# A change to a kernel

A Trainium2 kernel in raw Bass. Each change is traced through the code before it is run; then its result is given, and at the end why.

## The inputs

From the reference program:

~~~python
D_MODEL = 1024
BATCH = 1
SEQ = 1024
DEPTH = 1
DEC_BATCH = 8
DEC_SEQ = 4
PAST_LEN = 512
PAGE_SIZE = 128
CONV_W = D_MODEL // 4
POOL_W = D_MODEL // 4
N_HEADS = 8
HEAD_DIM = (D_MODEL - CONV_W - POOL_W) // N_HEADS
NSA_W = N_HEADS * HEAD_DIM
KV_HEADS = 2
GQA_GROUP = N_HEADS // KV_HEADS
KV_W = KV_HEADS * HEAD_DIM
CONV_WIDTH = 31
CONV_BUF = CONV_WIDTH - 1
POOL_WINDOWS = (2, 4, 8, 16)
POOL_GROUP_W = POOL_W // len(POOL_WINDOWS)
POOL_BUF = max(POOL_WINDOWS) - 1
CMP_STRIDE = 16
CMP_BLOCK = 2 * CMP_STRIDE
SLC_BLOCK = 64
SLC_TOPK = 16
WINDOW = 512
Q_BLOCK = 128
NUM_BUCKETS = 32
MAX_DISTANCE = 128
D_FF = -(-(8 * D_MODEL) // (3 * 256)) * 256
EPS = 1e-6
NEG = -1e30
FORCE = 1e4
OFF_POOL = 2 * CONV_W
OFF_Q = OFF_POOL + POOL_W
OFF_KV = OFF_Q + NSA_W
OFF_GATE = OFF_KV + 6 * KV_W
IN_W = OFF_GATE + 3 * N_HEADS
kernel_name = 'hybrid_conv_pool_nsa_decoder_step'
~~~

The reference program's inputs, by name, type and shape:

~~~text
x_prompt: float32 [1, 1024, 1024]
x_sample: float32 [8, 4, 1024]
cache_cmp_kv: float32 [1, 40, 128, 2, 2, 64]
cache_slc_kv: float32 [1, 40, 128, 2, 2, 64]
cache_win_kv: float32 [1, 8, 512, 2, 2, 64]
state_conv: float32 [1, 8, 30, 256]
state_pool: float32 [1, 8, 15, 256]
page_table: int32 [8, 4]
rel_bias: float32 [32, 8]
norm1: float32 [1, 1024]
w_in: float32 [1, 1024, 2072]
conv_dw: float32 [1, 31, 256]
conv_b: float32 [1, 256]
conv_ln_g: float32 [1, 256]
conv_ln_b: float32 [1, 256]
pool_w: float32 [1, 4, 64, 64]
pool_scale: float32 [1, 256]
cmp_pe_k: float32 [1, 32, 64]
cmp_wk: float32 [1, 32, 64, 64]
cmp_pe_v: float32 [1, 32, 64]
cmp_wv: float32 [1, 32, 64, 64]
w_out: float32 [1, 1024, 1024]
norm2: float32 [1, 1024]
w_gu: float32 [1, 1024, 5632]
w_down: float32 [1, 2816, 1024]
final_norm: float32 [1024]
~~~

## The kernel

This version passes the check below. Parts that the changes do not touch are left out, as marked.

~~~python
import math
from contextlib import ExitStack
import numpy as np
import concourse.bass as bass
from concourse import mybir
F32 = mybir.dt.float32
F32R = mybir.dt.float32r
I32 = mybir.dt.int32
ALU = mybir.AluOpType
ACT = mybir.ActivationFunctionType
AX = mybir.AxisListType.X
P = 128
D = 1024
T = 1024
NB, NS = 8, 4
TS = NB * NS
TT = T + TS
NT = T // P
KD = D // P
PAST, PAGE = 512, 128
NPG = PAST // PAGE
CONV_W, POOL_W, NH, HD, KVH = 256, 256, 8, 64, 2
GQ = NH // KVH
CW, CB = 31, 30
PB = 15
# ... lines 26 to 30 left out
KF = DFF // P
EPS, NEG = 1e-6, -1e30
OFF_POOL, OFF_Q = 2 * CONV_W, 2 * CONV_W + POOL_W
OFF_KV = OFF_Q + NH * HD
KVC = 6 * KVH * HD
KVG = KVC + 3 * NH
IN_W = OFF_KV + KVG
NCH = TT // 3
GE, UE = CB + NS, PB + NS
# ... lines 40 to 42 left out
FT = 2
NF = KF // FT
NLOOP = (NF - 3) // 2
WB = KD
WGU, WDN = 2 * FT, KD
# ... lines 48 to 50 left out
C_ID, C_OH, C_MN, C_MW, C_MC = 0, 128, 416, 480, 484
C_GM, C_VA, C_IW, C_FX, C_SEL, C_END = 612, 636, 637, 639, 669, 925
CMPN = 15
KC_L = NB * PAST + TT
KC_N = KC_L // STRIDE - 1
# ... lines 56 to 100 left out
def tile_rows(i):
    return P if i < NT else TS
SJOBS = [(G, br) for G in range(2) for br in range(3)]
NSJ = len(SJOBS)
# ... lines 105 to 108 left out
    cols = [(c, min(P, w - c)) for c in range(0, w, P)]
    return [cols[k:k + 4] for k in range(0, len(cols), 4)]
BOTH = 2
ORDER = [(0, 1), (0, 2), (BOTH, 0), (1, 1), (1, 2)]
# ... lines 113 to 138 left out
JOBS = [x for _, _, jobs, _ in steps() for x in jobs]
JOB = {x: k for k, x in enumerate(JOBS)}
NJ = len(JOBS)
LASTJOB = {n: k for k, (n, _) in enumerate(JOBS)}
def score_places():
    places, last, at = [], [0] * 4, 0
# ... lines 145 to 157 left out
U_Q, U_K, U_V, U_G = 6, 10, 14, 16
# ... lines 159 to 166 left out
            keys += [("P", j, k) for k in range(len(s_groups(j)))]
# ... lines 168 to 194 left out
def build(nc, A, out):
    ctx = ExitStack()
    with ctx:
        def sem(name):
            return ctx.enter_context(nc.semaphore(name))
        def at(name, shape, offset, dt=F32):
            return nc.alloc_sbuf_tensor_at(name, shape, dt, offset=offset)
# ... lines 202 to 205 left out
        bank = [t[:, 512 * k:512 * k + 512] for t in (psA, psB, psC, psD) for k in range(2)]
        scores = [psA, psB]
        cpk = at("cpk", [P, C_END], 16512)
        avg = at("avg", [P, P], 20224)
        featT = at("featT", [P, KD, TT], 20736)
        gB = at("gB", [P, D], 54528)
        small = at("small", [P, 64], 58624)
        nmax = at("nmax", [P, 4], 58880)
        mhalf, epsc = small[:, 0:1], small[:, 1:2]
        stat, ms, rstd = small[:, 2:11], small[:, 11:20], small[:, 20:29]
# ... lines 216 to 220 left out
        ident = cpk[:, C_ID:C_ID + P]
        M_Q, M_K, M_C, M_Z, M_S, M_L = 58912, 75808, 84256, 92704, 121376, 125952
# ... lines 223 to 303 left out
                wide[:, pj - 2, b, :].rearrange("p (n c) -> p n c", n=NPG)
        fH = at("fH", [P, KD, TT], M_Q, F32R)
        fL = at("fL", [P, KD, TT], M_Z, F32R)
# ... lines 307 to 323 stand in the diff
            "tri_in table_mm table_ev stab_mm stab_ev fvec_ev fvec_out btab_in tsel_done prep "
            "sq_done ms_done rstd_done xn_done turn_x evac_xa evac_xd state_turn state_ev "
            "z_mm zH_done zL_done sig_done glu_done uq_ev kv_ev kvt_mm kvt_a kvt_d perm_done valid_done last_out "
            "dve pool pairsum pool_d conv_done mean_mm yc_done sq2_done var_mm std_done norm_done silu_in lin_done "
# ... lines 328 to 340 stand in the diff
            if key in DRAINED_D:
                eng.wait_ge(s["turn_drain_d"], DRAINED_D[key])
            else:
                eng.wait_ge(s["turn_drain"], DRAINED_A[key])
        def z_order(m):
            return (1, 2, 0) if m == U_V + 1 else (0, 1, 2)
# ... lines 347 to 358 left out
        def ffn_order(eng, gu, dn):
            gu(0, WB)
            gu(1, WB + WGU)
            at = WB + 2 * WGU
            with eng.Fori(0, NLOOP) as t:
                for x in range(2):
                    w = t * (2 * (WGU + WDN)) + (at + (WGU + WDN) * x)
                    dn(t * 2 + x, w)
                    gu(t * 2 + (x + 2), w + WDN)
            f = 2 * NLOOP
            at += f * (WGU + WDN)
            dn(f, at)
            gu(f + 2, at + WDN)
            dn(f + 1, at + WDN + WGU)
            dn(f + 2, at + 2 * WDN + WGU)
        @block.sync
        def _(sp):
            def load_x(dst, i):
                n = tile_rows(i)
                src = A["x_prompt"][0, P * i:P * i + P, :] if i < NT else A["x_sample"].rearrange("b t d -> (b t) d")
                return sp.dma_start(dst[0:n, :], src)
# ... lines 380 to 458 left out
            def load_pages(pj):
# ... lines 460 to 462 left out
                for b in range(4):
# ... lines 464 to 470 left out
                    else:
                        sp.dma_start(slot[:, :, :], A["cache_win_kv"][0, 4 * G + b].rearrange(
# ... lines 473 to 478 left out
            sp.wait_ge(s["score_mm"], NSJ + NJ)
            def raw(w, par):
# ... lines 481 to 492 stand in the diff
                             ).then_inc(s[f"raw_in{m % 2}"], 16)
                for g in range(KVH):
# ... lines 495 to 500 stand in the diff
                for x in range(2 * FT):
                    c = (x % 2) * DFF + P * (x // 2)
                    sp.dma_start(raw(w + x, x % 2), w_gu[:, :, bass.ds(f * (FT * P) + c, P)]).then_inc(s[f"raw_in{x % 2}"], 48)
            def load_dn(f, w):
                for m in range(KD):
# ... lines 506 to 518 stand in the diff
        @block.tensor
        def _(pe):
            def turn_tile(dst, src, n):
                return pe.transpose(dst, src, ident[0:n, 0:n])
            def turn_norm(xs, done, filled, eva, evd, between):
                for i in range(NT + 1):
                    n = tile_rows(i)
                    pe.wait_ge(s[done], i + 1)
                    if i >= 2:
                        pe.wait_ge(s[eva], i - 1)
                        pe.wait_ge(s[evd], i - 1)
                    for k in range(KD):
                        b = bank[4 + 2 * (i % 2) + k // 4]
                        mm = turn_tile(b[:, P * (k % 4):P * (k % 4) + n], xs[i % 2][0:n, P * k:P * k + P], n)
                    mm.then_inc(s[filled], 1)
                    between(i)
            def tables():
# ... lines 536 to 538 left out
                for c in range(CMPN):
                    at = -(CBLK - 1) - STRIDE * (c - 8) - DLO
                    mm = pe.matmul(bank[1][:, NH * c:NH * c + NH], distt[:, at:at + P], rbias, start=True, stop=True)
                mm.then_inc(s["table_mm"], 1)
            def states():
# ... lines 544 to 550 left out
                for c in range(2):
                    mm = turn_tile(bank[7][:, 120 * c:120 * c + 120], stin[0:120, 2, P * c:P * c + P], 120)
                mm.then_inc(s["state_turn"], 1)
# ... lines 554 to 558 left out
            def z_chunk(m, n):
                c0, w = chunks[n]
                if n == 0 and m == U_V + 1:
                    pe.wait_ge(s["std_done"], 1)
                for k in range(KD):
                    for wt, mv in ((zH, xH), (zH, xL), (zL, xH)):
                        mm = pe.matmul(bank[3 * (m % 2) + n][:, 0:w], wt[:, m % 2, k, :], mv[:, k, c0:c0 + w],
# ... lines 566 to 754 left out
            def p_score(n, r):
# ... lines 756 to 761 left out
                else:
# ... lines 763 to 767 left out
                    for c in range(0, w, half_w):
                        cols = slice(k0 + c, k0 + c + half_w)
                        pe.matmul(sc[:, c:c + half_w], qS[:, g, r, :], kH[:, br - 1, g, cols], start=True, stop=False)
                        mm = pe.matmul(sc[:, c:c + half_w], qS[:, g, r, :], kL[:, br - 1, g, cols], start=False, stop=True)
                mm.then_inc(s["score_mm"], 1)
            def p_values(n, x):
# ... lines 774 to 777 left out
                if br == 0:
                    mm = pe.matmul(o, vcBD, pt, start=False, stop=False)
                else:
                    first = x == 0 and (g, br) == ORDER[0]
                    if first and i == 0:
                        pe.wait_ge(s["v_pad"], 4)
                    elif first:
                        pe.wait_ge(s["o_ev"], i)
                    kt = x if br == 1 else i + 1 - g_width(n) // P + x
                    vc = 256 * br + P * g
                    mm = pe.matmul(o, kvtok[:, kt, vc:vc + P], pt, start=first,
                                   stop=((g, br) == ORDER[-1] and x == len(g_tiles(n)) - 1))
                mm.then_inc(s["probT_used"], 1)
# ... lines 791 to 806 left out
            def unit_chunk(par, nk, mH, mL, n, ready):
                at, cw = chunks[n]
                for k in range(nk):
                    ready(n, k)
                    for wt, mv in ((wH, mH), (wH, mL), (wL, mH)):
                        mm = pe.matmul(bank[3 * par + n][:, 0:cw], wt[:, par, k, :], mv[:, k, at:at + cw],
                                       start=(k == 0 and mv is mH and wt is wH), stop=(k == nk - 1 and wt is wL))
                if n == 2:
                    mm.then_inc(s["unit_mm"], 1)
            def unit(w, par, nk, mH, mL, free, ready=lambda n, k: None):
                pe.wait_ge(s["wL_done"], w + 1)
# ... lines 818 to 865 stand in the diff
                last = not isinstance(f, int) or f < NF - 1
                pe.wait_ge(s["aL_done"], (f + 1) * (3 * FT))
                par = dn_par[0] % 2
                dn_par[0] += 1
                for m in range(KD):
                    if m >= 2 or not last:
                        D_ = f * KD + (m - 2)
# ... lines 873 to 889 stand in the diff
                sc_.wait_ge(s[f"z_in{m % 3}"], 32 * (m // 3 + 1))
                if m >= 2:
                    sc_.wait_ge(s["z_mm"], 3 * (m - 1))
                w = P if m < U_G else 3 * NH
                sc_.copy(zH[:, m % 2, :, 0:w], zraw[:, m % 3, :, 0:w]).then_inc(s["zH_done"], 1)
            def evac_x(p):
                n = tile_rows(p)
                sc_.wait_ge(s["turn_x"], p + 1)
                for hf in range(2):
# ... lines 899 to 916 left out
            for m in range(NU):
# ... lines 918 to 920 left out
                for x, n in enumerate(z_order(m)):
                    c0, w = chunks[n]
# ... lines 923 to 936 left out
                    elif m < U_G:
                        if m == U_V and n == 0:
                            sc_.wait_ge(s["fvec_out"], 16)
                        dst = (keysC, keysT, valsT)[(m - U_K) // 2][:, (m - U_K) % 2]
# ... lines 941 to 1054 left out
            def p_exp(n, r):
# ... lines 1056 to 1073 left out
                sc_.activation(prob(n, r)[:, 0:w], p_scores(n, r)[:, 0:w], ACT.Exp,
                               bias=nmax[:, job % 4:job % 4 + 1], scale=-1.0, accum_out=psums[q % 4][:, r:r + 1]).then_inc(s["exp_done"], 1)
            def out_tile(i):
                sc_.wait_ge(s["probT_used"], OUT_AFTER[i] + 1)
                sc_.copy(featT[:, 4:8, P * i:P * i + P], bank[6].rearrange("p (r t) -> p r t", r=GQ)
                         ).then_inc(s["o_ev"], 1)
            def round_w(w, par, nk):
                sc_.wait_ge(s[f"raw_in{par}"], half(w, par) * 48 + 48)
                if not (isinstance(w, int) and w < 2):
                    sc_.wait_ge(s["unit_mm"], w - 1)
                sc_.copy(wH[:, par, 0:nk, :], wraw[:, par, 0:nk, :]).then_inc(s["wH_done"], 1)
            late_exp = []
            for _, _, jobs, tiles in steps():
# ... lines 1087 to 1089 left out
                for n, x in tiles:
# ... lines 1091 to 1098 left out
                    else:
                        nturn[0] += 1
                    for o, last in OUT_AFTER.items():
# ... lines 1102 to 1115 stand in the diff
                    sc_.wait_ge(s["o_ev"], NT)
                sc_.copy(fH[:, k, :], featT[:, k, :]).then_inc(s["mixH_done"], 1)
# ... lines 1118 to 1141 stand in the diff
                for x in range(2 * FT):
# ... lines 1143 to 1154 stand in the diff
                            sc_.copy(aH[:, par, x // 2, at:at + cw], hid[:, n, :]).then_inc(s["aH_done"], 1)
            def dn(f, w):
                for m in range(KD):
                    if m < KD - 1:
                        round_w(w + (m + 1), (m + 1) % 2, FT)
                    elif not isinstance(f, int) or f < NF - 3 + 1:
                        round_w(w + KD, 0, KD)
                    elif f < NF - 1:
# ... lines 1163 to 1171 stand in the diff
            def link(op):
                chain[0] += 1
                op.then_inc(s["dve"], 1)
                dve.wait_ge(s["dve"], chain[0])
            dve.memset(mhalf, -0.5)
            dve.memset(epsc, EPS)
            dve.memset(avg[:, :], 1.0 / CONV_W)
            dve.memset(rbias[32:33, :], 1.0).then_inc(s["prep"], 1)
            def tables():
                dve.wait_ge(s["table_mm"], 1)
                dve.tensor_scalar(fvec, bank[0][0:NH, 0:BAND], -1.0, None, ALU.mult).then_inc(s["fvec_ev"], 1)
# ... lines 1183 to 1194 left out
            def states():
                dve.wait_ge(s["state_turn"], 1)
                for c in range(2):
                    for k in range(2):
                        dst = smp(glu[:, c, :], CB + T, GE, 0, CB)[:, 4 * k:4 * k + 4]
# ... lines 1200 to 1206 left out
            def norm(xs, outs, sq_, ms_, rs_, xn_, filled, evd, gain, base, free, between=lambda i: None, ahead=0):
                for i in range(-ahead, NT + 3):
                    a = i + ahead
                    if a <= NT:
                        dve.wait_ge(s[sq_], base + a + 1)
                        n = tile_rows(a)
                        dve.tensor_scalar(ms[0:n, a:a + 1], stat[0:n, a:a + 1], 1.0 / D, EPS, ALU.mult, ALU.add
                                          ).then_inc(s[ms_], 1)
                    if i < 0:
                        continue
                    n = tile_rows(i)
                    if i >= 2 and filled:
                        p, n1 = i - 2, tile_rows(i - 2)
                        dve.wait_ge(s[filled], p + 1)
                        if callable(evd):
                            evd(p)
                        else:
                            dve.tensor_copy(featT[:, 4:8, P * p:P * p + n1],
                                            bank[5 + 2 * (p % 2)].rearrange("p (k t) -> p k t", k=4)[:, :, 0:n1]
                                            ).then_inc(s[evd], 1)
                    if i <= NT:
                        dve.wait_ge(s[rs_], base + i + 1)
                        if i == 0:
                            dve.wait_ge(s[gain], 16)
                        free(i)
                        dve.scalar_tensor_tensor(out=outs[i % len(outs)][0:n, :], in0=xs(i)[0:n, :], scalar=rstd[0:n, i:i + 1],
                                                 in1=gB[0:n, :], op0=ALU.mult, op1=ALU.mult).then_inc(s[xn_], 1)
                    between(i)
# ... lines 1235 to 1242 left out
            def rest_z(m):
                dve.wait_ge(s["zH_done"], m + 1)
                w = P if m < U_G else 3 * NH
                dve.tensor_tensor(zL[:, m % 2, :, 0:w], zraw[:, m % 3, :, 0:w], zH[:, m % 2, :, 0:w].bitcast(F32), ALU.subtract
                                  ).then_inc(s["zL_done"], 1)
# ... lines 1248 to 1303 left out
            for x, (c, k) in enumerate(taps):
                if x % 6 == 5 and nextz <= U_V:
                    rest_z(nextz)
                    nextz += 1
                    if nextz in (10, 12):
                        pooled(nextz // 2 - 5)
                tap(c, k)
# ... lines 1311 to 1316 stand in the diff
                    y, b, o = ybuf[:, c, c0:c0 + w], bank[(6, 7, 3)[n]][:, 0:w], yc[:, c, c0:c0 + w]
                    if c0 == T:
                        y = smp(ybuf[:, c, :], CB + T, GE, 0, NS)
# ... lines 1320 to 1326 stand in the diff
            for c in range(2):
                dve.tensor_tensor(yc[:, c, :], yc[:, c, :], ystd, ALU.mult).then_inc(s["norm_done"], 1)
            rest_z(U_G)
            for i in range(NT + 1):
                n = tile_rows(i)
                dve.wait_ge(s["kvt_mm"], i + 1)
                dve.tensor_copy(kvtok[0:n, i, 4 * P:KVG], bank[6 + i % 2][0:n, 0:2 * P + 3 * NH]).then_inc(s["kvt_d"], 1)
            for kv, dst in ((0, ckT), (1, cvT)):
# ... lines 1335 to 1444 left out
            def group_weights(n):
# ... lines 1446 to 1448 left out
                dve.wait_ge(s["exp_done"], NSJ + LASTJOB[n] + 1)
                if q >= 4:
                    dve.wait_ge(s["scaled"], GQ * (q - 3))
                dve.reciprocal(rc, psums[q % 4]).then_inc(s["sum_read"], 1)
                dve.wait_ge(s["sum_read"], q + 1)
                c = KVC + NH * br + GQ * g
                dve.tensor_tensor(rc, rc, kvtok[:, i, c:c + GQ], ALU.mult).then_inc(s["rec_done"], 1)
                dve.wait_ge(s["rec_done"], q + 1)
            def weigh_head(n, r):
                p = prob(n, r)[:, 0:g_width(n)]
                dve.tensor_scalar(p, p, precs[DENSE[n] % 4][:, r:r + 1], None, ALU.mult).then_inc(s["scaled"], 1)
# ... lines 1460 to 1464 left out
            def link2(op):
                chain[0] += 1
                op.then_inc(s["dve"], 1)
                dve.wait_ge(s["dve"], chain[0])
            def rest_w(w, par, nk):
                dve.wait_ge(s["wH_done"], w + 1)
                dve.tensor_tensor(wL[:, par, 0:nk, :], wraw[:, par, 0:nk, :], wH[:, par, 0:nk, :].bitcast(F32), ALU.subtract
                                  ).then_inc(s["wL_done"], 1)
            for q, r, jobs, tiles in steps():
# ... lines 1474 to 1483 left out
                if r == 3 and rider(q) is not None:
                    c_scale(rider(q))
                for n, x in tiles:
                    if ("t", n, x) in DRAINED_D:
# ... lines 1488 to 1526 stand in the diff
                for x in range(2 * FT):
# ... lines 1528 to 1539 stand in the diff
                            n = y - 1
                            at, cw = chunks[n]
                            dve.wait_ge(s["aH_done"], F * 3 + (n + 1))
                            dve.tensor_tensor(aL[:, par, x // 2, at:at + cw], hid[:, n, :],
                                              aH[:, par, x // 2, at:at + cw].bitcast(F32), ALU.subtract).then_inc(s["aL_done"], 1)
            def dn(f, w):
                for m in range(KD):
                    if m < KD - 1:
                        rest_w(w + (m + 1), (m + 1) % 2, FT)
                    elif not isinstance(f, int) or f < NF - 3 + 1:
                        rest_w(w + KD, 0, KD)
# ... lines 1551 to 1557 stand in the diff
                        y = yT[:, m, at:at + cw]
# ... lines 1559 to 1569 stand in the diff
            def store(dst, src_):
                nst[0] += 1
                pool.dma_start(dst, src_).then_inc(s["stores"], 16)
# ... lines 1573 to 1577 left out
            def rstds(ms_, rs_, base):
                pool.wait_ge(s["prep"], 1)
                for i in range(NT + 1):
                    n = tile_rows(i)
                    pool.wait_ge(s[ms_], base + i + 1)
                    pool.tensor_tensor(rstd[0:n, i:i + 1], ms[0:n, i:i + 1], mhalf[0:n, :], ALU.pow).then_inc(s[rs_], 1)
# ... lines 1584 to 1595 left out
            pool.dma_start(scratch.ap(), fvec[:, None, :].to_broadcast([NH, P, BAND])).then_inc(s["fvec_out"], 16)
# ... lines 1597 to 1670 left out
            def in_turn(op):
                count[0] += 1
                op.then_inc(s["pool"], 1)
                pool.wait_ge(s["pool"], count[0])
            def split_keys(i):
                cols = slice(P * i, P * i + P)
# ... lines 1677 to 1686 left out
                pool.engine_nop().then_inc(s["k_split"], 1)
            def split_queries(i, g):
                gp, other = slice(HD * g, HD * g + HD), slice(HD * (1 - g), HD * (1 - g) + HD)
                q = qT[gp, :, P * i:P * i + P]
                if i:
                    pool.wait_ge(s["score_mm"], NSJ + LASTJOB[GROUPS.index((i - 1, g, 2))] + 1)
                in_turn(pool.tensor_copy(qS[gp, g, :, :], q))
                in_turn(pool.tensor_tensor(qS[other, g, :, :], q, qS[gp, g, :, :].bitcast(F32), ALU.subtract))
                pool.engine_nop().then_inc(s["q_split"], 1)
# ... lines 1696 to 1698 left out
            for n, (i, g, br) in enumerate(GROUPS):
                if g == 0 and br == 1 and i + 1 < NT:
                    pool.wait_ge(s["score_mm"], NSJ + LASTJOB[n] + 1)
                if (g, br) == (0, 1) and i + 1 < NT:
                    split_keys(i + 1)
                elif (g, br) == (0, 2):
                    if i + 1 < NT:
# ... lines 1706 to 1716 stand in the diff
_INS = ["x_prompt", "x_sample", "cache_cmp_kv", "cache_slc_kv", "cache_win_kv", "state_conv", "state_pool",
        "page_table", "rel_bias", "norm1", "w_in", "conv_dw", "conv_b", "conv_ln_g", "conv_ln_b", "pool_w",
        "pool_scale", "cmp_pe_k", "cmp_wk", "cmp_pe_v", "cmp_wv", "w_out", "norm2", "w_gu", "w_down", "final_norm"]
_KVR = KVH * HD * 2
_OUTS = [("y_prompt", (1, T, D), None), ("y_sample", (NB, NS, D), None),
         ("new_cmp_prompt", (T, _KVR), (1, 1, T, 2, KVH, HD)), ("new_slc_prompt", (T, _KVR), (1, 1, T, 2, KVH, HD)),
         ("new_win_prompt", (WINDOW, _KVR), (1, 1, WINDOW, 2, KVH, HD)),
         ("new_conv_prompt", (CB, CONV_W), (1, 1, CB, CONV_W)), ("new_pool_prompt", (PB, POOL_W), (1, 1, PB, POOL_W)),
         ("new_cmp_sample", (TS, _KVR), (1, NB, NS, 2, KVH, HD)), ("new_slc_sample", (TS, _KVR), (1, NB, NS, 2, KVH, HD)),
# ... lines 1726 to 1728 left out
def kernel(**inputs):
# ... lines 1730 to 1734 left out
    feed, A = {}, {}
    for n, a in arrays.items():
        feed[f"in_{n}"] = a
        A[n] = nc.dram_tensor(f"in_{n}", a.shape, mybir.dt.from_np(a.dtype), kind="ExternalInput").ap()
# ... lines 1739 to 1742 left out
~~~

## The check

Each version is built for the chip and then run in the instruction-level simulator with its race detector on. The run must end, and the outputs must be finite and agree with the reference within bounds. A version can fail by a data race, a semaphore race, a deadlock, NaN or inf, wrong values, a read of memory that it has not written, or a refusal by the build. The simulator fills memory that was never written with NaN and refuses most reads of bytes that still belong to an earlier tile.

## Change 1, to the kernel above

~~~diff
--- before.py
+++ after.py
@@ -307,17 +307,21 @@
         wraw = at("wraw", [P, 2, KD, P], 126496)
         wH = at("wH", [P, 2, KD, P], 134688, F32R)
         wL = at("wL", [P, 2, KD, P], 142880, F32R)
-        xt = at("xt", [P, NT + 1, D], 151072)
-        hid = at("hid", [P, 3, NCH], 187936)
-        backT = at("backT", [P, 2, TT], 192160)
-        xn2 = at("xn2", [P, 2, D], 200608)
-        aH = at("aH", [P, 2, FT, TT], 192160, F32R)
-        aL = at("aL", [P, 2, FT, TT], 209056, F32R)
+        xs = [at("xs0", [P, NT + 1, P], 151072), at("xs1", [P, NT + 1, P], 223264)]
+        gH = at("gH", [P, KD, TT], 155680, F32R)
+        gL = at("gL", [P, KD, TT], 189472, F32R)
+        accA = at("accA", [P, 768], 17024)
+        accB = at("accB", [P, TT - 768], 227872)
+        sqs = at("sqs", [P, 2, 384], 54528)
+        gain2 = at("gain2", [P, KD], 57600)
+        rstdB = at("rstdB", [P, TT], 58912)
+        hid = at("hid", [P, 3, NCH], 63136)
+        aH = at("aH", [P, 2, FT, TT], 67360, F32R)
+        aL = at("aL", [P, 2, FT, TT], 84256, F32R)
         yT = featT
-        yflat2 = yT[:, :, :].rearrange("p k t -> p (k t)")
-        yo = [yflat2[:, D * i:D * i + D] for i in range(NT)] + [hid[:, :, :].rearrange("p a b -> p (a b)")[:, 0:D]]
-        aH_sq = yT[:, 0, 0:D]
-        sqb = wraw[:, 1].rearrange("p k n -> p (k n)")
+        xo = at("xo", [P, NT + 1, D], 151072)
+        accf = at("accf", [P, (NT + 1) * P], 189472)
+        sqt = at("sqt", [P, 2, TT], 194080)
         scratch = nc.dram_tensor("bias_scratch", [NH, P, BAND], F32, kind="Internal")
         names = (
             "const_in pack_in table_in table4_in gain_in x_in0 x_in1 x_in2 x_in3 x_in4 x_in5 x_in6 x_in7 x_in8 state_in z_in0 z_in1 z_in2 chan_in poolw_in "
@@ -328,13 +332,17 @@
             "mix_done pool_mm newcols_done last_turn last_ev stores pzero "
             "late_zero turn_fill turn_drain page_in0 page_in1 page_in2 page_in3 cmpw_in0 cmpw_in1 cmpw_in2 cmpw_used cmp_ev posr_in "
             "gate_mm gate_ev qbd_done score_mm score_in exp_done sum_read cmp_scaled turn_drain_d probT_used keys_used out_done rec_done scaled o_ev v_pad k_split q_split prob_zero "
-            "x2_in mixH_done mixL_done raw_in0 raw_in1 wH_done wL_done unit_mm back_ev back_turn x_add "
-            "sq3 ms3 rstd3 xn3 turn3 evac3a evac3d silu_done hid_done aH_done aL_done y_add gain2_in gain3_in "
-            "y_done y_out").split()
+            "x2_in0 x2_in1 x_pad mixH_done mixL_done raw_in0 raw_in1 wH_done wL_done unit_mm third_mm out_ev rest_ev "
+            "acc_done moment_mm sd_done inv_done t_done silu_done up_scaled hid_done aH_done aL_done y_add gain2_in gain3_in "
+            "back_turn x_add sq_y accf_done sum_turn ms3 rstd3 y_done_d y_done_a y_out").split()
         s = {n: sem(n) for n in names}
         cpage = [sem(f"cmp_page{b}") for b in range(NB)]
         block = ctx.enter_context(nc.Block())
         chunks = [(NCH * n, NCH) for n in range(3)]
+        tchunks = [(0, 384), (384, 384), (768, TT - 768)]
+        def acc(n):
+            at, w = tchunks[n]
+            return accA[:, at:at + w] if n < 2 else accB[:, :]
         lnchunks = [(0, 512), (512, 512), (T, TS)]
         POOL_BANKS = ((3, 4, 5), (6, 7, 0))
         def wait_drained(eng, key):
@@ -481,12 +489,21 @@
                 if not (isinstance(w, int) and w < 2):
                     sp.wait_ge(s["wL_done"], w - 1)
                 return wraw[:, par]
+            def load_xs(m):
+                cols = slice(P * m, P * m + P)
+                if m < 2:
+                    sp.wait_ge(s["x_pad"], m + 1)
+                else:
+                    sp.wait_ge(s["unit_mm"], m - 1)
+                sp.dma_start(xs[m % 2][:, 0:NT, :], A["x_prompt"][0, :, cols].rearrange("(i p) n -> p i n", p=P)
+                             ).then_inc(s[f"x2_in{m % 2}"], 16)
+                sp.dma_start(xs[m % 2][0:TS, NT, :], A["x_sample"].rearrange("b t d -> (b t) d")[:, cols]
+                             ).then_inc(s[f"x2_in{m % 2}"], 16)
             for m in range(KD):
-                if m == 2:
-                    sp.wait_ge(s["o_ev"], NT)
-                    for i in range(NT + 1):
-                        load_x(xt[:, i, :], i).then_inc(s["x2_in"], 16)
-                    sp.dma_start(gB[:, :], A["norm2"].to_broadcast([P, D])).then_inc(s["gain2_in"], 16)
+                if m == 0:
+                    load_xs(0)
+                    with nc.allow_non_contiguous_dma(reason="per-channel gain"):
+                        sp.dma_start(gain2[:, :], A["norm2"][0].rearrange("(k p) -> p k", p=P)).then_inc(s["gain2_in"], 16)
                 slot = raw(m, m % 2)
                 cols = slice(P * m, P * m + P)
                 sp.dma_start(slot[:, 0:4, :], A["w_out"][0, 0:512, cols].rearrange("(k p) n -> p k n", p=P)
@@ -495,6 +512,8 @@
                     rows = 512 + GQ * HD * g
                     sp.dma_start(slot[HD * g:HD * g + HD, 4:8, :], A["w_out"][0, rows:rows + GQ * HD, cols].rearrange(
                         "(r d) n -> d r n", d=HD)).then_inc(s[f"raw_in{m % 2}"], 16)
+                if m >= 1:
+                    load_xs(m)
             w_gu = A["w_gu"][0].rearrange("(k p) n -> p k n", p=P)
             w_dn = A["w_down"][0].rearrange("(k p) n -> p k n", p=P)
             def load_gu(f, w):
@@ -506,13 +525,14 @@
                     sp.dma_start(raw(w + m, m % 2)[:, 0:FT, :], w_dn[:, bass.ds(f * FT, FT), P * m:P * m + P]
                                  ).then_inc(s[f"raw_in{m % 2}"], 48)
             ffn_order(sp, load_gu, load_dn)
-            sp.wait_ge(s["xn3"], NT + 1)
+            sp.wait_ge(s["acc_done"], 1)
+            sp.wait_ge(s["rest_ev"], 3 * KD)
             sp.dma_start(gB[:, :], A["final_norm"][None, :].to_broadcast([P, D])).then_inc(s["gain3_in"], 16)
             for i in range(NT + 1):
-                sp.wait_ge(s["y_done"], i + 1)
+                sp.wait_ge(s["y_done_a" if i % 2 else "y_done_d"], i // 2 + 1)
                 n = tile_rows(i)
                 dst = out["y_prompt"][0, P * i:P * i + P, :] if i < NT else out["y_sample"].rearrange("b t d -> (b t) d")
-                sp.dma_start(dst, yo[i][0:n, :]).then_inc(s["y_out"], 16)
+                sp.dma_start(dst, xo[0:n, i, :]).then_inc(s["y_out"], 16)
             sp.wait_ge(s["y_out"], 16 * (NT + 1))
             sp.wait_ge(s["stores"], 16 * STORES)
             sp.wait_ge(s["last_out"], 16 * LASTS)
@@ -818,48 +838,62 @@
                 for n in range(3):
                     free(n)
                     unit_chunk(par, nk, mH, mL, n, ready)
-            def turn_back(u0, srcT, m):
-                for q in range(3):
-                    u = u0 + q
-                    if u >= 2:
-                        pe.wait_ge(s["x_add"], u - 1)
+            def out_unit(m):
+                par = m % 2
+                pe.wait_ge(s["wL_done"], m + 1)
+                pe.wait_ge(s[f"x2_in{par}"], 32 * (m // 2 + 1))
+                for n, (c0, cw) in enumerate(tchunks):
+                    if m >= 2:
+                        pe.wait_ge(s["out_ev"], 3 * (m - 2) + n + 1)
+                        pe.wait_ge(s["rest_ev"], 3 * (m - 2) + n + 1)
+                    b = bank[3 * par + n]
                     for x in range(3):
-                        i = 3 * q + x
-                        n = tile_rows(i)
-                        mm = turn_tile(bank[6 + q0[0] % 2][0:n, P * x:P * x + P], srcT[:, P * i:P * i + n], P)
-                    q0[0] += 1
-                    mm.then_inc(s["back_turn"], 1)
-            q0 = [0]
+                        pe.matmul(b[:, P * x:P * x + P], xs[par][:, 3 * n + x, :], ident, start=(x == 0), stop=False,
+                                  is_transpose=True)
+                    for k in range(KD):
+                        if m == n == 0:
+                            pe.wait_ge(s["mixL_done"], k + 1)
+                        for wt, mv in ((wH, fH), (wH, fL), (wL, fH)):
+                            mm = pe.matmul(b[:, 0:cw], wt[:, par, k, :], mv[:, k, c0:c0 + cw], start=False,
+                                           stop=(k == KD - 1 and wt is wL))
+                    mm.then_inc(s["third_mm" if n < 2 else "unit_mm"], 1)
             pe.wait_ge(s["exp_done"], NSJ + NJ)
-            for m in range(KD + 1):
-                if m < KD:
-                    unit(m, m % 2, KD, fH, fL, lambda n: pe.wait_ge(s["back_ev"], m - 1) if m >= 2 and n == 0 else None,
-                         lambda n, k: pe.wait_ge(s["mixL_done"], k + 1) if m == n == 0 else None)
-                if m >= 1:
-                    pe.wait_ge(s["back_ev"], m)
-                    turn_back(3 * (m - 1), backT[:, (m - 1) % 2, :], m - 1)
-            def gate_between(i):
-                for n, after in ((0, 4), (1, 7), (2, 8)):
-                    if i == after:
-                        pe.wait_ge(s["wL_done"], WB + 1)
-                        pe.wait_ge(s["evac3d"], 3 * n + 3)
-                        unit_chunk(0, KD, fH, fL, n, lambda n, k: None)
-            turn_norm([xn2[:, 0, :], xn2[:, 1, :]], "xn3", "turn3", "evac3a", "evac3d", gate_between)
+            for m in range(KD):
+                out_unit(m)
+            def moments():
+                pe.wait_ge(s["acc_done"], 1)
+                pe.wait_ge(s["out_ev"], 3 * KD)
+                pe.wait_ge(s["rest_ev"], 3 * KD)
+                for n, (c0, cw) in enumerate(tchunks):
+                    pe.matmul(bank[(6, 7, 5)[n]][:, 0:cw], avg[:, :], acc(n), start=True, stop=True).then_inc(s["moment_mm"], 1)
+            def first_gu():
+                pe.wait_ge(s["wL_done"], WB + 1)
+                for n in range(3):
+                    pe.wait_ge(s["out_ev"], 3 * (KD - 2) + n + 1)
+                    pe.wait_ge(s["rest_ev"], 3 * (KD - 2) + n + 1)
+                    unit_chunk(0, KD, gH, gL, n, lambda n, k: pe.wait_ge(s["rest_ev"], 3 * (KD - 1) + n + 1)
+                               if k == KD - 1 else None)
+                    if n == 1:
+                        moments()
             def gu(f, w):
                 for x in range(2 * FT):
                     if isinstance(f, int) and f == x == 0:
+                        first_gu()
                         continue
                     F = f * FT + x // 2
                     if x % 2 == 0:
-                        free = lambda n: pe.wait_ge(s["silu_done"], F * 3 + (n - 2)) if x == 2 else before(f, 6, n)
+                        free = lambda n: pe.wait_ge(s["t_done"], F * 3 + (n - 2)) if x == 2 else before(f, 6, n)
                     else:
                         free = lambda n: pe.wait_ge(s["hid_done"], F * 3 + (n - 2)) if x == 3 else before(f, 7, n)
-                    unit(w + x, x % 2, KD, fH, fL, free)
+                    unit(w + x, x % 2, KD, gH, gL, free)
             def before(f, m, n):
                 if isinstance(f, int) and f == 0:
-                    return
-                if isinstance(f, int) and f == 1:
-                    pe.wait_ge(s["silu_done" if m == 6 else "hid_done"], 3 * (FT - 1) + n + 1)
+                    pe.wait_ge(s["out_ev"], 3 * (KD - 1) + n + 1)
+                    pe.wait_ge(s["rest_ev"], 3 * (KD - 1) + n + 1)
+                    if n == 2:
+                        pe.wait_ge(s["sd_done"], 3)
+                elif isinstance(f, int) and f == 1:
+                    pe.wait_ge(s["t_done" if m == 6 else "hid_done"], 3 * (FT - 1) + n + 1)
                 else:
                     pe.wait_ge(s["y_add"], ((f - 2) * KD + m) * 3 + (n + 2))
             def dn(f, w):
@@ -873,17 +907,31 @@
                         free = lambda n: pe.wait_ge(s["y_add"], D_ * 3 + (n + 2))
                     else:
                         F = f * FT + (2 * FT - 1)
-                        free = lambda n: pe.wait_ge(s["silu_done" if m == 0 else "hid_done"], F * 3 + (n + 1))
+                        free = lambda n: pe.wait_ge(s["t_done" if m == 0 else "hid_done"], F * 3 + (n + 1))
                     unit(w + m, m % 2, FT, aH[:, par], aL[:, par], free)
                     if isinstance(f, int) and f == NF - 1 and m >= 2:
                         turn_y(m - 2)
             def turn_y(m):
                 pe.wait_ge(s["y_add"], 3 * (KD * (NF - 1) + m + 1) + 1)
-                turn_back(3 * (KD + m), yT[:, m, :], m)
+                for q in range(3):
+                    u = 3 * m + q
+                    if u >= 2:
+                        pe.wait_ge(s["x_add"], u - 1)
+                    for x in range(3):
+                        i = 3 * q + x
+                        n = tile_rows(i)
+                        mm = turn_tile(bank[6 + u % 2][0:n, P * x:P * x + P], yT[:, m, P * i:P * i + n], P)
+                    mm.then_inc(s["back_turn"], 1)
             dn_par = [0]
             ffn_order(pe, gu, dn)
             turn_y(KD - 2)
             turn_y(KD - 1)
+            for n in range(3):
+                pe.wait_ge(s["accf_done"], KD + n - 1)
+                for x in range(3):
+                    i = 3 * n + x
+                    mm = turn_tile(bank[n][:, P * x:P * x + P], accf[:, P * i:P * i + P], P)
+                mm.then_inc(s["sum_turn"], 1)
         @block.scalar
         def _(sc_):
             def round_z(m):
@@ -1102,14 +1150,6 @@
                         if last == pu - 2:
                             out_tile(o)
             out_tile(NT - 1)
-            def square(base, i):
-                n = tile_rows(i)
-                at = (NT + 1) * (base - 1) + i
-                if at:
-                    sc_.wait_ge(s["sq3"], at)
-                sc_.activation(sqb2[base - 1][0:n, :], xt[0:n, i, :], ACT.Square, accum_out=stat[0:n, i:i + 1]
-                               ).then_inc(s["sq3"], 1)
-            sqb2 = [aH_sq, sqb]
             sc_.wait_ge(s["stores"], 16 * STORES)
             for k in range(KD):
                 if k == 4:
@@ -1118,24 +1158,17 @@
             for m in range(KD):
                 if m >= 1:
                     round_w(m + 1, (m + 1) % 2, KD)
-                sc_.wait_ge(s["unit_mm"], m + 1)
-                if m >= 2:
-                    sc_.wait_ge(s["back_turn"], 3 * (m - 1))
-                for n, (at, w) in enumerate(chunks):
-                    op = sc_.copy(backT[:, m % 2, at:at + w], bank[3 * (m % 2) + n][:, 0:w])
-                op.then_inc(s["back_ev"], 1)
-            sc_.wait_ge(s["x_add"], 3 * KD)
-            square(1, 0)
-            square(1, 1)
-            for i in range(NT + 1):
-                n = tile_rows(i)
-                if i + 2 <= NT:
-                    square(1, i + 2)
-                sc_.wait_ge(s["turn3"], i + 1)
-                for hf in range(2):
-                    op = sc_.copy(fH[:, 4 * hf:4 * hf + 4, P * i:P * i + n],
-                                  bank[4 + 2 * (i % 2) + hf].rearrange("p (k t) -> p k t", k=4)[:, :, 0:n])
-                op.then_inc(s["evac3a"], 1)
+                if m == 0:
+                    sc_.wait_ge(s["mixL_done"], KD)
+                    sc_.wait_ge(s["gain2_in"], 16)
+                for n, (at, w) in enumerate(tchunks):
+                    if n < 2:
+                        sc_.wait_ge(s["third_mm"], 2 * m + n + 1)
+                    else:
+                        sc_.wait_ge(s["unit_mm"], m + 1)
+                    b = bank[3 * (m % 2) + n][:, 0:w]
+                    sc_.activation(gH[:, m, at:at + w], b, ACT.Copy, scale=gain2[:, m:m + 1])
+                    sc_.copy(yT[:, m, at:at + w], b).then_inc(s["out_ev"], 1)
             def gu(f, w):
                 par = gu_par[0] % 2
                 gu_par[0] += 1
@@ -1143,12 +1176,15 @@
                     F = f * FT + x // 2
                     nxt_dn = x == 2 * FT - 1 and not (isinstance(f, int) and f == 0)
                     round_w(w + (x + 1), (x + 1) % 2, FT if nxt_dn else KD)
-                    sc_.wait_ge(s["unit_mm"], w + (x + 1))
+                    if isinstance(f, int) and f == x == 0:
+                        for n, (at, cw) in enumerate(tchunks):
+                            sc_.wait_ge(s["moment_mm"], n + 1)
+                            sc_.activation(rstdB[:, at:at + cw], bank[(6, 7, 5)[n]][:, 0:cw], ACT.Sqrt, bias=epsc,
+                                           scale=CONV_W / D).then_inc(s["sd_done"], 1)
                     for n in range(3):
                         if x % 2 == 0:
-                            if not (isinstance(f, int) and f == 0 and x == 0):
-                                sc_.wait_ge(s["aL_done"], F * 3 + (n - 2))
-                            sc_.activation(hid[:, n, :], bank[n][:, 0:NCH], ACT.Silu).then_inc(s["silu_done"], 1)
+                            sc_.wait_ge(s["t_done"], F * 3 + (n + 1))
+                            sc_.activation(hid[:, n, :], hid[:, n, :], ACT.Silu).then_inc(s["silu_done"], 1)
                         else:
                             sc_.wait_ge(s["hid_done"], F * 3 + (n + 1))
                             at, cw = chunks[n]
@@ -1163,9 +1199,21 @@
                         round_w(w + KD, 0, FT)
             gu_par = [0]
             ffn_order(sc_, gu, dn)
-            sc_.wait_ge(s["x_add"], 6 * KD)
-            for i in range(NT + 1):
-                square(2, i)
+            base = 3 * KD * (NF - 1) + 1
+            for m in range(KD - 1):
+                sc_.wait_ge(s["y_add"], base + 3 * (m + 1))
+                if m >= 2:
+                    sc_.wait_ge(s["accf_done"], m - 1)
+                sc_.activation(sqt[:, m % 2, :], yT[:, m, :], ACT.Square).then_inc(s["sq_y"], 1)
+            m = KD - 1
+            sc_.wait_ge(s["accf_done"], m - 2)
+            for n, (at, cw) in enumerate(tchunks):
+                sc_.wait_ge(s["y_add"], base + 3 * m + min(n + 2, 3))
+                sc_.activation(sqt[:, m % 2, at:at + cw], yT[:, m, at:at + cw], ACT.Square).then_inc(s["sq_y"], 1)
+            sc_.wait_ge(s["x_add"], 3 * KD)
+            for i in range(1, NT, 2):
+                sc_.wait_ge(s["rstd3"], i // 3 + 1)
+                sc_.activation(xo[:, i, :], xo[:, i, :], ACT.Copy, scale=rstd[:, i:i + 1]).then_inc(s["y_done_a"], 1)
         @block.vector
         def _(dve):
             chain = [0]
@@ -1311,6 +1359,7 @@
             assert nextz == U_V
             dve.wait_ge(s["dve"], chain[0])
             dve.engine_nop().then_inc(s["conv_done"], 1)
+            rest_z(U_V)
             dve.wait_ge(s["mean_mm"], 1)
             for n, (c0, w) in enumerate(lnchunks):
                 for c in range(2):
@@ -1320,7 +1369,6 @@
                         b, o = (v.rearrange("p (b t) -> p b t", t=NS) for v in (b, o))
                     op = dve.tensor_tensor(o, y, b, ALU.subtract)
             op.then_inc(s["yc_done"], 1)
-            rest_z(U_V)
             rest_z(U_V + 1)
             dve.wait_ge(s["std_done"], 1)
             link(dve.reciprocal(ystd, ystd))
@@ -1488,39 +1536,31 @@
                         turn_copy(("t", n, x))
             for w in range(2):
                 rest_w(w, w, KD)
-            def add_back(u0, m, par):
+            def scale_back(m):
                 cols = slice(P * m, P * m + P)
                 for q in range(3):
-                    dve.wait_ge(s["back_turn"], u0 + q + 1)
-                    b = bank[6 + (u0 + q) % 2].rearrange("p (x n) -> p x n", n=P)
+                    dve.wait_ge(s["back_turn"], 3 * m + q + 1)
+                    b = bank[6 + (3 * m + q) % 2].rearrange("p (x n) -> p x n", n=P)
                     k = 3 if q < 2 else 2
-                    x = xt[:, 3 * q:3 * q + k, cols]
-                    op = dve.tensor_tensor(x, x, b[:, 0:k], ALU.add)
+                    op = dve.tensor_tensor(xo[:, 3 * q:3 * q + k, cols], b[:, 0:k],
+                                           gB[:, cols][:, None, :].to_broadcast([P, k, P]), ALU.mult)
                     if q == 2:
-                        op = dve.tensor_tensor(xt[0:TS, NT, cols], xt[0:TS, NT, cols], b[0:TS, 2], ALU.add)
+                        op = dve.tensor_tensor(xo[0:TS, NT, cols], b[0:TS, 2], gB[0:TS, cols], ALU.mult)
                     op.then_inc(s["x_add"], 1)
             for k in range(KD):
                 dve.wait_ge(s["mixH_done"], k + 1)
                 dve.tensor_tensor(fL[:, k, :], featT[:, k, :], fH[:, k, :].bitcast(F32), ALU.subtract
                                   ).then_inc(s["mixL_done"], 1)
-            dve.wait_ge(s["x2_in"], 16 * (NT + 1))
-            for m in range(KD + 1):
-                rest_w_at = m + 1
-                if 1 <= m < KD:
-                    rest_w(rest_w_at, rest_w_at % 2, KD)
+            dve.wait_ge(s["gain2_in"], 16)
+            for m in range(KD):
                 if m >= 1:
-                    add_back(3 * (m - 1), m - 1, 0)
-            dve.wait_ge(s["x_add"], 3 * KD)
-            def rest_norm(i):
-                n = tile_rows(i)
-                dve.wait_ge(s["evac3a"], i + 1)
-                for hf in range(2):
-                    o = (slice(None), slice(4 * hf, 4 * hf + 4), slice(P * i, P * i + n))
-                    op = dve.tensor_tensor(fL[o], bank[4 + 2 * (i % 2) + hf].rearrange("p (k t) -> p k t", k=4)[:, :, 0:n],
-                                           fH[o].bitcast(F32), ALU.subtract)
-                op.then_inc(s["evac3d"], 1)
-            norm(lambda i: xt[:, i, :], [xn2[:, 0, :], xn2[:, 1, :]], "sq3", "ms3", "rstd3", "xn3", "turn3", rest_norm,
-                 "gain2_in", 0, lambda i: dve.wait_ge(s["turn3"], i - 1) if i >= 2 else None)
+                    rest_w(m + 1, (m + 1) % 2, KD)
+                for n, (c0, cw) in enumerate(tchunks):
+                    dve.wait_ge(s["out_ev"], 3 * m + n + 1)
+                    o = gH[:, m, c0:c0 + cw]
+                    dve.scalar_tensor_tensor(out=gL[:, m, c0:c0 + cw], in0=bank[3 * (m % 2) + n][:, 0:cw],
+                                             scalar=gain2[:, m:m + 1], in1=o.bitcast(F32), op0=ALU.mult,
+                                             op1=ALU.subtract).then_inc(s["rest_ev"], 1)
             def gu(f, w):
                 par = gu_par[0] % 2
                 gu_par[0] += 1
@@ -1528,12 +1568,22 @@
                     F = f * FT + x // 2
                     nxt_dn = x == 2 * FT - 1 and not (isinstance(f, int) and f == 0)
                     rest_w(w + (x + 1), (x + 1) % 2, FT if nxt_dn else KD)
+                    if isinstance(f, int) and f == x == 0:
+                        for n, (c0, cw) in enumerate(tchunks):
+                            dve.wait_ge(s["sd_done"], n + 1)
+                            dve.reciprocal(rstdB[:, c0:c0 + cw], rstdB[:, c0:c0 + cw]).then_inc(s["inv_done"], 1)
+                        dve.wait_ge(s["inv_done"], 3)
+                    dve.wait_ge(s["unit_mm"], w + (x + 1))
                     if x % 2 == 0:
+                        for n, (c0, cw) in enumerate(chunks):
+                            if not (isinstance(f, int) and f == x == 0):
+                                dve.wait_ge(s["aL_done"], F * 3 + (n - 2))
+                            dve.tensor_tensor(hid[:, n, :], bank[n][:, 0:NCH], rstdB[:, c0:c0 + cw], ALU.mult
+                                              ).then_inc(s["t_done"], 1)
                         continue
-                    dve.wait_ge(s["unit_mm"], w + (x + 1))
                     for y in range(4):
                         if y < 3:
-                            dve.wait_ge(s["silu_done"], F * 3 + (y + 1))
+                            dve.wait_ge(s["up_scaled"], F * 3 + (y + 1))
                             dve.tensor_tensor(hid[:, y, :], bank[3 + y][:, 0:NCH], hid[:, y, :], ALU.mult
                                               ).then_inc(s["hid_done"], 1)
                         if y >= 1:
@@ -1551,7 +1601,9 @@
                     elif f < NF - 1:
                         rest_w(w + KD, 0, FT)
                     if isinstance(f, int) and f == NF - 1 and m >= 2:
-                        add_back(3 * (KD + m - 2), m - 2, 0)
+                        if m == 2:
+                            dve.wait_ge(s["gain3_in"], 16)
+                        scale_back(m - 2)
                     dve.wait_ge(s["unit_mm"], w + (m + 1))
                     dve.wait_ge(s["y_add"], (f * KD + m) * 3 + 1)
                     for n, (at, cw) in enumerate(chunks):
@@ -1559,11 +1611,19 @@
                         dve.tensor_tensor(y, y, bank[3 * (m % 2) + n][:, 0:cw], ALU.add).then_inc(s["y_add"], 1)
             gu_par = [0]
             ffn_order(dve, gu, dn)
-            add_back(3 * (2 * KD - 2), KD - 2, 0)
-            add_back(3 * (2 * KD - 1), KD - 1, 0)
-            dve.wait_ge(s["x_add"], 6 * KD)
-            norm(lambda i: xt[:, i, :], yo, "sq3", "ms3", "rstd3", "y_done", None, None, "gain3_in", NT + 1,
-                 lambda i: None, ahead=1)
+            scale_back(KD - 2)
+            scale_back(KD - 1)
+            for n in range(3):
+                t = slice(3 * n, 3 * n + 3)
+                dve.wait_ge(s["sum_turn"], n + 1)
+                link2(dve.tensor_reduce(stat[:, t], bank[n][:, 0:3 * P].rearrange("p (x n) -> p x n", n=P), AX, ALU.add))
+                dve.tensor_scalar(ms[:, t], stat[:, t], 1.0 / D, EPS, ALU.mult, ALU.add).then_inc(s["ms3"], 1)
+            dve.wait_ge(s["x_add"], 3 * KD)
+            for i in range(0, NT + 1, 2):
+                n = tile_rows(i)
+                dve.wait_ge(s["rstd3"], i // 3 + 1)
+                dve.tensor_scalar(xo[0:n, i, :], xo[0:n, i, :], rstd[0:n, i:i + 1], None, ALU.mult
+                                  ).then_inc(s["y_done_d"], 1)
         @block.gpsimd
         def _(pool):
             nst = [0]
@@ -1706,11 +1766,44 @@
                         split_queries(i + 1, 0)
                 elif (g, br) == (1, 2) and i + 1 < NT:
                     split_queries(i + 1, 1)
-            rstds("ms3", "rstd3", 0)
-            pool.wait_ge(s["mixL_done"], KD)
-            pool.wait_ge(s["sq3"], NT + 1)
-            pool.memset(yT[:, :, :], 0.0).then_inc(s["y_add"], 1)
-            rstds("ms3", "rstd3", NT + 1)
+            pool.wait_ge(s["score_mm"], NSJ + NJ)
+            pool.memset(xs[0][:, NT, :], 0.0).then_inc(s["x_pad"], 1)
+            pool.wait_ge(s["o_ev"], NT)
+            pool.memset(xs[1][:, NT, :], 0.0).then_inc(s["x_pad"], 1)
+            for m in range(KD):
+                for n, (c0, cw) in enumerate(tchunks):
+                    pool.wait_ge(s["out_ev"], 3 * m + n + 1)
+                    y = yT[:, m, c0:c0 + cw]
+                    sq = acc(n) if m == 0 else sqs[:, n % 2, 0:cw]
+                    in_turn(pool.tensor_tensor(sq, y, y, ALU.mult))
+                    if m:
+                        in_turn(pool.tensor_tensor(acc(n), acc(n), sq, ALU.add))
+            pool.engine_nop().then_inc(s["acc_done"], 1)
+            pool.engine_nop().then_inc(s["y_add"], 1)
+            pool.wait_ge(s["inv_done"], 3)
+            def gu(f, w):
+                for x in range(FT):
+                    F = f * FT + x
+                    for n, (c0, cw) in enumerate(chunks):
+                        pool.wait_ge(s["silu_done"], F * 3 + (n + 1))
+                        pool.tensor_tensor(hid[:, n, :], hid[:, n, :], rstdB[:, c0:c0 + cw], ALU.mult
+                                           ).then_inc(s["up_scaled"], 1)
+            ffn_order(pool, gu, lambda f, w: None)
+            pool.wait_ge(s["unit_mm"], WB + NF * WGU)
+            pool.memset(accf[:, TT:], 0.0)
+            for m in range(1, KD - 1):
+                pool.wait_ge(s["sq_y"], m + 1)
+                first = sqt[:, 0, :] if m == 1 else accf[:, 0:TT]
+                pool.tensor_tensor(accf[:, 0:TT], first, sqt[:, m % 2, :], ALU.add).then_inc(s["accf_done"], 1)
+                pool.wait_ge(s["accf_done"], m)
+            for n, (c0, cw) in enumerate(tchunks):
+                pool.wait_ge(s["sq_y"], KD + n)
+                a = accf[:, c0:c0 + cw]
+                pool.tensor_tensor(a, a, sqt[:, (KD - 1) % 2, c0:c0 + cw], ALU.add).then_inc(s["accf_done"], 1)
+            for n in range(3):
+                t = slice(3 * n, 3 * n + 3)
+                pool.wait_ge(s["ms3"], n + 1)
+                pool.tensor_tensor(rstd[:, t], ms[:, t], mhalf.to_broadcast([P, 3]), ALU.pow).then_inc(s["rstd3"], 1)
 STORES = 3 + 4 + 1 + NB
 LASTS = 2 + 2 * NB
 NPHYS = 40
~~~

### Trace

1. Hunks in order.
- Layout: `xt`, `backT`, `xn2` go. New are `xs`, `gH`, `gL`, `accA`, `accB`, `sqs`, `gain2`, `rstdB`, `xo`, `accf`, `sqt`. `hid`, `aH`, `aL` move.
- Semaphores are renamed, and `tchunks`/`acc` are added.
- SP: `load_xs`, a `gain2` load, and new waits on the `final_norm` load into `gB`, which stays after `ffn_order`. Output comes from `xo`.
- PE: `out_unit`, `moments`, `first_gu`, new `free` waits, `turn_y`, sum turns in banks 0-2.
- ACT: scaled evacuation, Sqrt, in-place Silu, final squares, odd output tiles.
- DVE: `rest_z(U_V)` earlier, `scale_back`, `gL`, `t_done`, final reduction, even output tiles.
- Pool: pads, sums of squares, `up_scaled`, `accf`, `rstd`.

2. Space in bytes. `xs0` is 151072+4608=155680. `gH` and `gL` take 33792 each, to 189472 and 223264. `xs1` ends at 227872 and `accB` at 229024. The limit is 224 KiB = 229376, so it fits. `accA` covers 17024..20096: `ident` (16512..17024) and `avg` (20224) survive. `rstdB`, `hid`, `aH`, `aL` fill 58912..101152, over `fH`/`fL`. Their first writer is ACT's Sqrt after `moment_mm`, and PE issues the moments after every out unit, so `fH` has been read.

3. Does the residual transpose seed the bank properly? Transpose x=0 has `start=True`, x=1,2 have False. The Trainium skill says the first flag clears the bank's bits, a clear bit means overwrite, and an fp32 transpose sets the bits. The matmuls with `start=False` then add. For n=2, cw=288=128+128+32, and `xs[..][:, NT, :]` is zeroed under `x_pad` before the DMA of rows 0..31. Seeded correctly.

4. Out-unit counts. ACT waits `third_mm` 2m+n+1 or `unit_mm` m+1. DVE waits `out_ev` before reading the same bank, so ACT and DVE do not meet there. PE at m=2, n=0 waits for `out_ev` 1 and `rest_ev` 1. The last trip, m=7, waits 16..18. `yT` aliases `featT`; ACT waits `mixL_done` KD before overwriting. These hold.

5. Scale of the moments: `avg` is 1/256, times `CONV_W / D`=1/4, gives 1/1024. Bank 5 is freed by `before` waiting `sd_done` 3 at n=2. `first_gu` chunk 2 (704..1056) at k=7 waits `rest_ev` 24. Gate and up are each multiplied by `rstdB`: t, Silu, Pool's `up_scaled`, then DVE's `hid_done`. `hid` is rewritten only after `aL_done`. The maths closes.

6. `rest_z(U_V)` now precedes the `mean_mm` wait. It needs `zH_done` 15, from ACT's `round_z(14)`. The ACT and PE calls around it are left out, so their placement cannot be judged.

7. Weight numbering: DFF=2816, KF=22, NF=11, NLOOP=4, WB=8, WGU=4, WDN=8. The order is gu(0)@8, gu(1)@12, a loop from 16 adding 96 in all, then dn(8)@112, gu(10)@120, dn(9)@124, dn(10)@132. Weights of dn(10) are 132..139.

8. Pool's `accf` memset. `pool.wait_ge(s["unit_mm"], WB + NF * WGU)` waits for 52, but gu(10) ends at 124. Pool's other knowledge is `silu_done` 66, which follows unit 122 (`unit_mm` 123). `accf[:, TT:]` is bytes 193696..194080, the start of `gL[:, 1, :]`, which PE reads in chunk 0 of unit 123. Does anything order that read first? `unit_mm` 124 is waited for by DVE only before `hid_done`, and Pool does not wait on `hid_done` there. The pair is therefore unordered in the printed lines, though in time the read is likely to come early in the unit, well before the memset.

9. Does the `final_norm` gain arrive when it is now used? Formerly its first use was after all of the FFN. Now DVE's `dn` contains:
`if m == 2: dve.wait_ge(s["gain3_in"], 16)`, under `isinstance(f, int) and f == NF - 1 and m >= 2`, which is dn(10).
The load that increments `gain3_in` follows `ffn_order(sp, load_gu, load_dn)` in SP's stream, so SP must first get past every wait for weights up to 139.

10. SP's waits: `raw(w, par)` does `sp.wait_ge(s["wL_done"], w - 1)`. `load_dn` calls `raw(w + m, m % 2)`. For dn(10): m=5, weight 137, needs 136. m=6, weight 138, needs 137. m=7, weight 139, needs 138.

11. DVE's side in dn(10): at entry weight 132 has been rested (`wL_done` 133). m=0 rests 133 (134). m=1 rests 134 (135). m=2 calls `rest_w(w + 3)`, weight 135 (136), and then reaches the `gain3_in` wait. `rest_w` is the only visible source of `wL_done`, and the one for weight 136 comes at m=3, after this wait.

12. So `wL_done` stands at 136. SP passes weight 137 and stops at weight 138, wanting 137. `gB`'s DMA is behind it. DVE wants `gain3_in` 16. Can another engine break this? Only DVE raises `wL_done`, and no other printed line raises `gain3_in`. Is the entry count too low by one? The preceding dn(9) at m=7 calls `rest_w(w + KD, 0, FT)`, which is weight 132 and nothing further. The cycle stands: two waits, independent of timing.

13. Remaining tail. `sq_y` reaches 10 and Pool waits 8, 9, 10. `accf_done` reaches 9 and PE waits 7, 8, 9. `sqt` slot reuse is covered by `m - 1`. `xo` (to 187936) overwrites `xs0`/`gH` only after `back_turn`, past every `gH` read. `sqs` and `gain2` lie under `gB`, whose load waits `acc_done` and `rest_ev` 24. These agree.

14. Two faults. The memset of step 8 is unordered but narrow, and whether the two accesses ever meet depends on timing. The SP/DVE cycle of steps 9-12 holds on every schedule. The run is expected to stop in dn(10) with SP on `wL_done` 137 and DVE on `gain3_in` 16. A race report from step 8 is the main alternative.

Verdict before the run: it deadlocks (chance of passing: 3 in 100).

### Result

The version failed with a data race.

~~~text
RaceCondition: Single-core race (core 0)
WRITE(accf_128) without proper synchronization with prior op READ(gL_118) which is PE instruction #7913, but this WRITE is only synchronized with PE instructions through #7908.
Prior Instruction I-7777 :  PE Matmult out=[dt.float32@psB_set+512:[[1024, 128], [1, 352]]] in=[dt.float32r@gL_118_set+1056:[[8448, 128], [1, 352]], dt.float32r@wH_113_set+1152:[[2048, 128], [1, 128]]] start_tensor_calc=False stop_tensor_calc=False tile_size=(128, 128) tile_position=(0, 0) 
Current Instruction I-13198 :  PL Memset wait:S[unit_mm]>=52 out=[dt.float32@accf_128_set+1056:[[1152, 128], [1, 96]]] mode=Const constant=0 
~~~

## Trying a fix

Step 8 found it: I-13198, Pool's `accf` memset, is released at `unit_mm` 52, while I-7777 reads `gL` in unit 123. The count omits nine `dn` blocks; 124 supplies the order. Steps 9-12's `gain3_in` cycle also stands, so the load must move ahead of dn(10)'s weights.

~~~diff
--- before.py
+++ after.py
@@ -522,11 +522,12 @@
                     sp.dma_start(raw(w + x, x % 2), w_gu[:, :, bass.ds(f * (FT * P) + c, P)]).then_inc(s[f"raw_in{x % 2}"], 48)
             def load_dn(f, w):
+                if isinstance(f, int) and f == NF - 1:
+                    sp.wait_ge(s["acc_done"], 1)
+                    sp.wait_ge(s["rest_ev"], 3 * KD)
+                    sp.dma_start(gB[:, :], A["final_norm"][None, :].to_broadcast([P, D])).then_inc(s["gain3_in"], 16)
                 for m in range(KD):
                     sp.dma_start(raw(w + m, m % 2)[:, 0:FT, :], w_dn[:, bass.ds(f * FT, FT), P * m:P * m + P]
                                  ).then_inc(s[f"raw_in{m % 2}"], 48)
             ffn_order(sp, load_gu, load_dn)
-            sp.wait_ge(s["acc_done"], 1)
-            sp.wait_ge(s["rest_ev"], 3 * KD)
-            sp.dma_start(gB[:, :], A["final_norm"][None, :].to_broadcast([P, D])).then_inc(s["gain3_in"], 16)
             for i in range(NT + 1):
                 sp.wait_ge(s["y_done_a" if i % 2 else "y_done_d"], i // 2 + 1)
@@ -1790,5 +1791,5 @@
                                            ).then_inc(s["up_scaled"], 1)
             ffn_order(pool, gu, lambda f, w: None)
-            pool.wait_ge(s["unit_mm"], WB + NF * WGU)
+            pool.wait_ge(s["unit_mm"], WB + NF * WGU + (NF - 2) * WDN)
             pool.memset(accf[:, TT:], 0.0)
             for m in range(1, KD - 1):
~~~

The new count is 8 + 44 + 72 = 124, the end of gu(10), so every `gL` read precedes the memset; PE reaches it without Pool's later work. The gain load now comes before weight 132, so DVE's wait at m=2 no longer blocks weight 138. Both waits guarding `gB` move with it and were met before dn(10). The unrun tail, with its counts and aliases, is the remaining risk; its printed counts agree. Chance of passing: 86 in 100.

The patched version passed the check.

The pass confirms that the two edits together leave no race and no deadlock that the check finds; neither was run alone, so the run does not prove that the moved gain load was needed, and the patched version was not run on a chip. The patch cures the fault. Pool gives up clearing the `accf` tail during unit 123, and the change's layout stays whole.

## Why change 1 failed

The race detector's message asks that the write be synchronized with the prior read. Pool's count of 52 was met long before, but its wait for `silu_done` 66 holds the memset behind unit 122, whose last matmul is #7908. The read, #7913, is the fifth matmul of unit 123. The last matmul of unit 123 raises `unit_mm` to 124, and the Trainium skill says that matmuls complete in program order, so the new wait covers every read of `gL`. Before the change there was no `accf`; Pool's memset of `yT` there stood behind `mixL_done` and `sq3`.

On a chip the race is unclear. PE needs five matmuls, while Pool waits for scaling, Silu and its own multiplies, so a lost read looks unlikely, but nothing forbids it (not run).

The trace in hindsight. Step 8 found the exact pair, bytes and missing edge. Step 14 ranked it below the cycle. Its words "narrow, and whether the two accesses ever meet depends on timing" hold for time, but its expectation that the run would stop in dn(10) was false, and so was the verdict: the race detector asks for an order, whether or not the accesses meet.

Place in the program was not weighed either. The memset is released around unit 123, whereas the cycle of steps 9 to 12 closes only in dn(10), on weights 132 to 139. Step 7's own numbers put the race first.

The cycle recounts correctly from the code, but no run reached it: the race ended the failing one, and the patched version issues the `gB` load before the weights of dn(10).

To carry over. When a buffer is laid over one that is still read, order its first write to the bytes still read after the last of those reads. If the wait for that is a count, include every unit up to that read that increments the semaphore. Treat a missing order as a failure in its own right, and rank it against a deadlock by which of the two the run reaches first.
